# A change to a kernel

A Trainium2 kernel in Tile. Each change is traced through the code before it is run; then its result is given, and at the end why.

## The inputs

From the reference program:

~~~python
D_MODEL = 2048
BATCH = 1
SEQ = 512
DEPTH = 1
HEAD_DIM = 128
FOX_HEADS = 8
RET_HEADS = 8
FOX_WIDTH = FOX_HEADS * HEAD_DIM
RET_WIDTH = RET_HEADS * HEAD_DIM
N_BRANCH = 2
Q_BLOCK = 128
RET_CHUNK = 128
N_GROUPS = 4
EXPERTS_PER_GROUP = 8
N_EXPERTS = N_GROUPS * EXPERTS_PER_GROUP
TOP_K = 2
D_EXPERT = 512
EXPERT_BLOCK = 128
ROPE_BASE = 10000.0
EPS = 1e-6
IN_WIDTH = 3 * FOX_WIDTH + FOX_HEADS + 4 * RET_WIDTH + N_BRANCH * D_MODEL
kernel_name = 'fox_retnet_hier_moe_block'
_drawn_inputs = setup_inputs
def setup_inputs(seed: int = 0) -> dict:
    key = jax.random.key(seed)
    ks = jax.random.split(key, 20)
    f32 = jnp.float32
    nrm = lambda k, shape, scale: jax.random.normal(k, shape, f32) * scale
    x = jax.random.normal(ks[0], (BATCH, SEQ, D_MODEL), f32)
    offsets = jax.random.randint(ks[1], (BATCH, 1), 0, 1024, dtype=jnp.int32)
    positions = offsets + jnp.arange(SEQ, dtype=jnp.int32)[None, :]
    return {
        'x': x,
        'positions': positions,
        'norm_mix_w': 1.0 + nrm(ks[2], (DEPTH, D_MODEL), 0.02),
        'w_in': nrm(ks[3], (DEPTH, D_MODEL, IN_WIDTH), D_MODEL ** -0.5),
        'fox_b_f': 2.0 + nrm(ks[4], (DEPTH, FOX_HEADS), 0.1),
        'ret_gn_w': 1.0 + nrm(ks[5], (DEPTH, RET_WIDTH), 0.02),
        'w_branch': nrm(ks[6], (DEPTH, N_BRANCH, FOX_WIDTH, D_MODEL), FOX_WIDTH ** -0.5),
        'b_gate': nrm(ks[7], (DEPTH, N_BRANCH, D_MODEL), 0.01),
        'w_out': nrm(ks[8], (DEPTH, D_MODEL, D_MODEL), D_MODEL ** -0.5),
        'norm_ffn_w': 1.0 + nrm(ks[9], (DEPTH, D_MODEL), 0.02),
        'w_router_group': nrm(ks[10], (DEPTH, D_MODEL, N_GROUPS), D_MODEL ** -0.5),
        'b_router_group': nrm(ks[11], (DEPTH, N_GROUPS), 0.01),
        'w_router_expert': nrm(ks[12], (DEPTH, D_MODEL, N_EXPERTS), D_MODEL ** -0.5),
        'b_router_expert': nrm(ks[13], (DEPTH, N_EXPERTS), 0.01),
        'w1': nrm(ks[14], (DEPTH, N_EXPERTS, D_MODEL, D_EXPERT), D_MODEL ** -0.5),
        'w3': nrm(ks[15], (DEPTH, N_EXPERTS, D_MODEL, D_EXPERT), D_MODEL ** -0.5),
        'w2': nrm(ks[16], (DEPTH, N_EXPERTS, D_EXPERT, D_MODEL), D_EXPERT ** -0.5),
        'norm_final_w': 1.0 + nrm(ks[17], (D_MODEL,), 0.02),
    }
def setup_inputs(seed=0):
    import zlib
    import numpy as np
    out = dict(_drawn_inputs(seed))
    spreads = {}
    factors = {'ret_gn_w': 4.189,
     'b_gate': 8.0,
     'b_router_group': 22.255,
     'b_router_expert': 4.861,
     'norm_final_w': 7.997,
     'fox_b_f': 3.283,
     'norm_ffn_w': 3.441}
    for name, (base, spread) in spreads.items():
        noise = np.random.default_rng([zlib.crc32(name.encode()), seed]).standard_normal(out[name].shape)
        drawn = base * np.exp(spread * noise) if base else spread * noise
        out[name] = jnp.asarray(drawn.astype(out[name].dtype))
    for name, factor in factors.items():
        out[name] = (out[name] * factor).astype(out[name].dtype)
    return out
~~~

## The kernel

This version passes the check below.

~~~python
import math
from contextlib import ExitStack
import concourse.bass as bass
import concourse.tile as tile
from concourse import mybir
from concourse.bass import ds, IndirectOffsetOnAxis
from concourse.masks import make_identity
from concourse._compat import with_exitstack
F32 = mybir.dt.float32
F32R = mybir.dt.float32r
BF = mybir.dt.bfloat16
I32 = mybir.dt.int32
AF = mybir.ActivationFunctionType
OP = mybir.AluOpType
AX = mybir.AxisListType
PSUM = bass.MemoryType.PSUM
DRAM = bass.MemoryType.DRAM
P = 128
D = 2048
T = 512
NT = T // P
KT = D // P
H = 8
NG = 4
EPG = 8
NE = 32
DE = 512
SLOTS = 64
MAXBLK = 15
EPS = 1e-6
NEG = -1e30
ROPE_BASE = 10000.0
def units_a():
    u = []
    for q in range(2):
        u += [("fv", q, g) for g in range(4)]
        for h in range(4 * q, 4 * q + 4):
            u += [("fq", h, 0), ("fk", h, 0)]
    for q in range(2):
        u += [("rv", q, g) for g in range(4)]
        for h in range(4 * q, 4 * q + 4):
            u += [("rq", h, 0), ("rk", h, 0), ("rg", h, 0)]
    for j in range(KT):
        u += [("g0", j, 0), ("g1", j, 0)]
    u += [("br", j, 0) for j in range(KT)]
    for c in range(4):
        u += [("wo", c, g) for g in range(4)]
    return u
class Stream:
    def __init__(self, nc, raw, split):
        self.nc, self.raw, self.split = nc, raw, split
        self.src, self.cur, self.half = None, None, 2
    def first(self, src):
        self.cur, self.half = self.raw.tile([P, 2, 2048], F32, name="wraw"), 0
        self.src = src
    def unit(self, src_of=None):
        nc = self.nc
        if self.half == 2:
            self.cur, self.half = self.raw.tile([P, 2, 2048], F32, name="wraw"), 0
            nc.sync.dma_start(self.cur, src_of())
        w = self.cur[:, self.half, :]
        hi = self.split.tile([P, 2048], F32R, name="whi")
        lo = self.split.tile([P, 2048], F32R, name="wlo")
        n = 2048
        if self.src is not None:
            n = 512 if self.half == 0 else 2048
        for q in range(2048 // n):
            c = slice(q * n, (q + 1) * n)
            if self.src is not None:
                nc.sync.dma_start(w[:, c], self.src[:, self.half, c])
                if n < 2048:
                    self.fill(q)
            nc.scalar.copy(hi[:, c], w[:, c])
            nc.vector.tensor_sub(lo[:, c], w[:, c], hi[:, c].bitcast(F32))
        self.half += 1
        if self.half == 2:
            self.src = None
        return hi, lo
def bcast_rows(src, off, n):
    return bass.AP(tensor=src.tensor, offset=src.offset + off, ap=[[0, P], [1, n]])
def rsqrt(nc, pool, v, n):
    t = pool.tile([P, n], F32, name="rs_t")
    w = pool.tile([P, n], F32, name="rs_w")
    nc.vector.tensor_scalar(t.bitcast(I32), v.bitcast(I32), 1, None, op0=OP.logical_shift_right)
    nc.vector.tensor_scalar(w.bitcast(I32), t.bitcast(I32), -1.0, float(0x5F3759DF),
                            op0=OP.mult, op1=OP.add)
    for _ in range(3):
        if n == 1:
            nc.vector.scalar_tensor_tensor(t, w, v, w, op0=OP.mult, op1=OP.mult)
        else:
            nc.vector.tensor_mul(t, w, w)
            nc.vector.tensor_mul(t, t, v)
        nc.vector.tensor_scalar(t, t, -0.5, 1.5, op0=OP.mult, op1=OP.add)
        nc.vector.tensor_mul(w, w, t)
    return w
@with_exitstack
def hybrid_block(ctx, tc, a, out, dbg=None):
    nc = tc.nc
    dbg = dbg or {}
    order = units_a()
    pool = lambda name, bufs=1, **k: tc.tile_pool(name=name, bufs=bufs, **k)
    hold = lambda name, bufs=1, **k: ctx.enter_context(pool(name, bufs, **k))
    def dump(name, ap, sl=None):
        if name in dbg:
            dst = dbg[name] if sl is None else dbg[name][sl]
            nc.sync.dma_start(dst, ap)
    ctx.enter_context(tc.manual_schedule(engines={mybir.EngineType.SP}))
    consts = hold("consts")
    small = hold("small", 3)
    dram = hold("dram", 1, space=DRAM)
    raw = hold("raw", 2)
    split = hold("split", 2)
    stream = Stream(nc, raw, split)
    pos = [0]
    def unit(kind, i, g=0):
        assert order[pos[0]] == (kind, i, g), (order[pos[0]], kind, i, g)
        k = pos[0]
        pos[0] += 1
        if k == 0:
            stream.first(a["wA"][0].rearrange("p (u n) -> p u n", u=2))
        return stream.unit(lambda: a["wA"][k // 2].rearrange("p (u n) -> p u n", u=2))
    nmw = consts.tile([P, KT], F32, name="nmw")
    nc.sync.dma_start(nmw, a["norm_mix_w"])
    ident = consts.tile([P, P], F32, name="ident")
    make_identity(nc, ident)
    nfw = consts.tile([P, KT], F32, name="nfw")
    nc.gpsimd.dma_start(nfw, a["norm_ffn_w"])
    gates_d = [[dram.tile([P, T], F32, name=f"gate{n}_{j}") for j in range(KT)] for n in range(2)]
    c_d = dram.tile([H, T], F32, name="c_d")
    ybuf = dram.tile([2 * T, D], F32, name="ybuf")
    scL = ExitStack()
    xin = scL.enter_context(pool("xload", 3, side="right"))
    scX = ExitStack()
    xp = scX.enter_context(pool("xn", 1))
    xh = xp.tile([P, KT, T], F32R, name="xh")
    xl = xp.tile([P, KT, T], F32R, name="xl")
    scP = ExitStack()
    pj = scP.enter_context(pool("pj", 4, space=PSUM))
    psS = scP.enter_context(pool("psS", 2, space=PSUM))
    psT = scP.enter_context(pool("psT", 2, space=PSUM))
    scT = ExitStack()
    ca = scT.enter_context(pool("ca", 1, reuse_waits="tile"))
    at = scT.enter_context(pool("at", 2, reuse_waits="tile"))
    def work(name, shape=(P, T), dtype=F32):
        return at.tile(list(shape), dtype, name=name, tag="work", bufs=6)
    rcol = ca.tile([P, NT], F32, name="rcol")
    rrow = ca.tile([P, T], F32, name="rrow")
    xts = {}
    def load_x(g, part=None):
        if g not in xts:
            xts[g] = xin.tile([P, 4, T], F32, name="xt")
        xt = xts[g]
        parts = range(4) if part is None else (part,)
        nc.sync.dma_start(xt[:, parts[0]:parts[-1] + 1], a["xT"][:, 4 * g + parts[0]:4 * g + parts[-1] + 1])
        for kk in parts:
            k = 4 * g + kk
            nc.scalar.activation(xh[:, k], xt[:, kk], AF.Copy, scale=nmw[:, k:k + 1])
            nc.vector.scalar_tensor_tensor(xl[:, k], xt[:, kk], nmw[:, k:k + 1], xh[:, k].bitcast(F32),
                                           op0=OP.mult, op1=OP.subtract)
    stream.fill = lambda q: load_x(0, q)
    def inv_rms():
        ss = small.tile([P, NT], F32, name="ss4")
        for t in range(NT):
            xt = xin.tile([P, D], F32, name="xt")
            nc.sync.dma_start(xt, a["x"][t * P:(t + 1) * P])
            nc.scalar.activation(xt, xt, AF.Square, accum_out=ss[:, t:t + 1])
        nc.vector.tensor_scalar(ss, ss, 1.0 / D, EPS, op0=OP.mult, op1=OP.add)
        nc.vector.tensor_copy(rcol, rsqrt(nc, small, ss, NT))
        rr = psT.tile([P, NT, P], F32, name="pt")
        for t in range(NT):
            nc.tensor.matmul(rr[:, t], rcol[:, t:t + 1].to_broadcast([P, P]), ident, start=True, stop=True)
        nc.scalar.copy(rrow, rr.rearrange("p a b -> p (a b)"))
    def proj_T(kind, i):
        hi, lo = unit(kind, i)
        acc = pj.tile([P, T], F32, name="acc")
        for k in range(KT):
            wh, wl = hi[:, k * P:(k + 1) * P], lo[:, k * P:(k + 1) * P]
            nc.tensor.matmul(acc, wh, xh[:, k], start=(k == 0), stop=False)
            nc.tensor.matmul(acc, wh, xl[:, k], start=False, stop=False)
            nc.tensor.matmul(acc, wl, xh[:, k], start=False, stop=(k == KT - 1))
        return acc
    def proj_V(kind, q):
        v = [at.tile([P, T], F32, name="v", bufs=8) for _ in range(NT)]
        accs = [pj.tile([P, T], F32, name="acc") for _ in range(NT)]
        for g in range(4):
            if kind == "fv" and q == 0 and g:
                load_x(g)
            hi, lo = unit(kind, q, g)
            for t in range(NT):
                for kk in range(4):
                    k = 4 * g + kk
                    s = slice(t * P, (t + 1) * P)
                    wh, wl = hi[:, kk * T:(kk + 1) * T], lo[:, kk * T:(kk + 1) * T]
                    nc.tensor.matmul(accs[t], xh[:, k, s], wh, start=(k == 0), stop=False)
                    nc.tensor.matmul(accs[t], xh[:, k, s], wl, start=False, stop=False)
                    nc.tensor.matmul(accs[t], xl[:, k, s], wh, start=False, stop=(k == KT - 1))
        if kind == "fv" and q == 0:
            inv_rms()
        for t in range(NT):
            nc.scalar.activation(v[t], accs[t], AF.Copy, scale=rcol[:, t:t + 1])
        return v
    v = proj_V("fv", 0)
    cq = ca.tile([P, NT, H], F32, name="cq")
    def decay():
        wf = xin.tile([P, KT, H], F32, name="wf", bufs=1)
        nc.gpsimd.dma_start(wf, a["w_f"])
        wfs = xin.tile([P, KT, 40], F32R, name="wfs", bufs=1)
        zz = work("zz", (P, KT, 24))
        nc.vector.memset(zz, 0.0)
        nc.vector.tensor_copy(wfs[:, :, H:32], zz)
        nc.vector.tensor_copy(wfs[:, :, 0:H], wf)
        nc.vector.tensor_sub(wfs[:, :, 32:40], wf, wfs[:, :, 0:H].bitcast(F32))
        acc = pj.tile([P, T], F32, name="acc")
        for k in range(KT):
            nc.tensor.matmul(acc[:40], wfs[:, k], xh[:, k], start=(k == 0), stop=False)
            nc.tensor.matmul(acc[:40], wfs[:, k], xl[:, k], start=False, stop=(k == KT - 1))
        bf = ca.tile([H, 1], F32, name="bf")
        nc.gpsimd.dma_start(bf, a["fox_b_f"])
        z = work("z", (H, T))
        e = work("e", (H, T))
        m = work("m", (H, T))
        c = work("c", (H, T))
        nc.scalar.copy(e, acc[32:40])
        nc.vector.tensor_add(z, acc[0:H], e)
        nc.vector.tensor_mul(z, z, rrow[0:H])
        nc.vector.tensor_scalar_add(z, z, bf)
        nc.vector.scalar_tensor_tensor(e, z, -1.0, z, op0=OP.mult, op1=OP.max)
        nc.scalar.activation(e, e, AF.Exp, scale=-1.0)
        nc.scalar.activation(e, e, AF.Ln, bias=1.0)
        nc.vector.scalar_tensor_tensor(m, z, 0.0, e, op0=OP.min, op1=OP.subtract)
        nc.vector.memset(e, 1.0)
        nc.vector.tensor_tensor_scan(c, e, m, 0.0, op0=OP.mult, op1=OP.add)
        nc.gpsimd.dma_start(c_d, c)
        pt = psT.tile([P, 4, P], F32, name="pt")
        for t in range(NT):
            nc.tensor.transpose(pt[:, t, :H], c[:, t * P:(t + 1) * P], ident[:H, :H])
        nc.vector.tensor_copy(cq, pt[:, :, :H])
        dump("c", c)
    zero = at.tile([P, P], F32, name="zero", bufs=1)
    nc.gpsimd.memset(zero, 0.0)
    def fox_head(h, v):
        acc = proj_T("fq", h)
        qT = at.tile([P, T], F32, name="qT")
        nc.vector.scalar_tensor_tensor(qT, acc, 1.0 / math.sqrt(P), rrow, op0=OP.mult, op1=OP.mult)
        acc = proj_T("fk", h)
        kT = at.tile([P, T], F32, name="kT")
        nc.vector.tensor_mul(kT, acc, rrow)
        ck = at.tile([P, T], F32, name="ck", bufs=1)
        nc.gpsimd.dma_start(ck, bcast_rows(c_d, h * T, T))
        po = psT.tile([P, 4, P], F32, name="pt")
        hs = slice((h % 4) * P, (h % 4 + 1) * P)
        for t in range(NT):
            n = (t + 1) * P
            ts_ = slice(t * P, n)
            S = psS.tile([P, T], F32, name="S")
            nc.tensor.matmul(S[:, :n], qT[:, ts_], kT[:, :n], start=True, stop=True)
            s = work("s")
            nc.vector.scalar_tensor_tensor(s[:, :n], S[:, :n], cq[:, t, h:h + 1], ck[:, :n],
                                           op0=OP.add, op1=OP.subtract)
            nc.gpsimd.affine_select(s[:, ts_], s[:, ts_], pattern=[[-1, P]], compare_op=OP.is_ge,
                                    fill=NEG, base=0, channel_multiplier=1)
            mx = small.tile([P, 1], F32, name="mx")
            nc.vector.reduce_max(mx, s[:, :n], axis=AX.X)
            nm = small.tile([P, 1], F32, name="nm")
            nc.vector.tensor_scalar_mul(nm, mx, -1.0)
            sm = small.tile([P, 1], F32, name="sm")
            nc.scalar.activation(s[:, :n], s[:, :n], AF.Exp, bias=nm, accum_out=sm)
            rs = small.tile([P, 1], F32, name="rs")
            nc.vector.reciprocal(rs, sm)
            nc.vector.tensor_scalar_mul(s[:, :n], s[:, :n], rs)
            pp = psS.tile([P, T], F32, name="S")
            for j in range(t + 1):
                nc.tensor.transpose(pp[:, j * P:(j + 1) * P], s[:, j * P:(j + 1) * P], ident)
            pT = work("pT")
            nc.vector.tensor_copy(pT[:, :n], pp[:, :n])
            for j in range(t + 1):
                nc.tensor.matmul(po[:, t], v[j][:, hs], pT[:, j * P:(j + 1) * P],
                                 start=(j == 0), stop=(j == t))
        done = nc.scalar.copy(oT[h], po.rearrange("p a b -> p (a b)"))
        with tc.issue_after(done.ins):
            nc.scalar.dma_start(ybuf[h * P:(h + 1) * P].rearrange("p (a b) -> p a b", b=P),
                                zero[:, None, :].to_broadcast([P, D // P, P]))
    def rope_tables():
        cst = ca.tile([P, 2], F32, name="cst")
        nc.gpsimd.dma_start(cst, a["rope"])
        pi = work("pi", dtype=I32)
        nc.gpsimd.dma_start(pi, bcast_rows(a["positions"], 0, T))
        ang = work("ang")
        kk = work("kk")
        cos = ca.tile([P, T], F32, name="cos")
        sin = ca.tile([P, T], F32, name="sin")
        nc.vector.tensor_copy(ang, pi)
        nc.vector.tensor_scalar_mul(ang, ang, cst[:, 0:1])
        nc.vector.tensor_scalar(kk, ang, 1.0 / (2 * math.pi), 12582912.0, op0=OP.mult, op1=OP.add)
        nc.vector.tensor_scalar(kk, kk, 12582912.0, None, op0=OP.subtract)
        c1, c2 = 6.28125, 2029.0 / 2 ** 20
        for c in (c1, c2, 2 * math.pi - c1 - c2):
            nc.vector.scalar_tensor_tensor(ang, kk, -c, ang, op0=OP.mult, op1=OP.add)
        nc.vector.tensor_scalar(ang, ang, 3.1415925, -3.1415925, op0=OP.min, op1=OP.max)
        nc.scalar.activation(sin, ang, AF.Sin)
        nc.vector.tensor_scalar_mul(sin, sin, cst[:, 1:2])
        nc.vector.scalar_tensor_tensor(kk, ang, -1.0, ang, op0=OP.mult, op1=OP.max)
        nc.vector.tensor_scalar(kk, kk, -1.0, math.pi / 2, op0=OP.mult, op1=OP.add)
        nc.scalar.activation(cos, kk, AF.Sin)
        nc.vector.tensor_mul(cos, cos, rrow)
        nc.vector.tensor_mul(sin, sin, rrow)
        return cos, sin
    def rotate(acc, cos, sin, name):
        sw = work("sw")
        nc.scalar.copy(sw[0:64], acc[64:128])
        nc.scalar.copy(sw[64:128], acc[0:64])
        r = at.tile([P, T], F32, name=name)
        nc.vector.tensor_mul(r, acc, cos)
        nc.gpsimd.tensor_mul(sw, sw, sin)
        nc.vector.tensor_add(r, r, sw)
        return r
    def ret_head(h, v, cos, sin, gnw):
        qr = rotate(proj_T("rq", h), cos, sin, "qT")
        kr = rotate(proj_T("rk", h), cos, sin, "kT")
        acc = proj_T("rg", h)
        rg = work("rg")
        sg = work("sg")
        nc.vector.tensor_mul(rg, acc, rrow)
        nc.scalar.activation(sg, rg, AF.Sigmoid)
        nc.vector.tensor_mul(rg, rg, sg)
        dec = at.tile([P, T], F32, name="ck", bufs=1)
        nc.gpsimd.dma_start(dec, a["decay"][h])
        W = []
        for j in range(NT):
            n = T - j * P
            S = psS.tile([P, T], F32, name="S")
            nc.tensor.matmul(S[:, :n], kr[:, j * P:(j + 1) * P], qr[:, j * P:], start=True, stop=True)
            w = work(f"W{j}", (P, n))
            nc.vector.tensor_mul(w, S[:, :n], dec[:, :n])
            W.append(w)
        po = psT.tile([P, 4, P], F32, name="pt")
        hs = slice((h % 4) * P, (h % 4 + 1) * P)
        for t in range(NT):
            for j in range(t + 1):
                nc.tensor.matmul(po[:, t], W[j][:, (t - j) * P:(t - j + 1) * P], v[j][:, hs],
                                 start=(j == 0), stop=(j == t))
        st = small.tile([P, NT, 6], F32, name="st")
        mv = small.tile([P, NT, 2], F32, name="mv")
        for t in range(NT):
            nc.vector.bn_stats(st[:, t], po[:, t])
            nc.vector.bn_aggr(mv[:, t], st[:, t])
        ve = small.tile([P, NT], F32, name="ve")
        nc.vector.tensor_scalar(ve, mv[:, :, 1], EPS, None, op0=OP.add)
        r = rsqrt(nc, small, ve, NT)
        on = work("on", (P, NT, P))
        for t in range(NT):
            nc.vector.tensor_scalar(on[:, t], po[:, t], mv[:, t, 0:1], r[:, t:t + 1],
                                    op0=OP.subtract, op1=OP.mult)
        pp = psS.tile([P, T], F32, name="S")
        for t in range(NT):
            nc.tensor.transpose(pp[:, t * P:(t + 1) * P], on[:, t], ident)
        nc.vector.scalar_tensor_tensor(oT[H + h], pp, gnw[:, h:h + 1], rg, op0=OP.mult, op1=OP.mult)
    decay()
    scL.close()
    scA = ExitStack()
    o_pool = scA.enter_context(pool("oT", 1, side="right", reuse_waits="tile"))
    oT = [o_pool.tile([P, T], F32, name=f"oT{i}") for i in range(2 * H)]
    for q in range(2):
        if q:
            v = proj_V("fv", q)
        for h in range(4 * q, 4 * q + 4):
            fox_head(h, v)
    cos, sin = rope_tables()
    gnw = ca.tile([P, H], F32, name="gnw")
    nc.gpsimd.dma_start(gnw, a["ret_gn_w"])
    for q in range(2):
        v = proj_V("rv", q)
        for h in range(4 * q, 4 * q + 4):
            ret_head(h, v, cos, sin, gnw)
    bg = ca.tile([P, 2, KT], F32, name="bg")
    nc.gpsimd.dma_start(bg, a["b_gate"])
    for j in range(KT):
        for n in range(2):
            acc = proj_T(f"g{n}", j)
            g = work("gs")
            nc.vector.tensor_mul(g, acc, rrow)
            nc.scalar.activation(g, g, AF.Sigmoid, bias=bg[:, n, j:j + 1])
            nc.scalar.dma_start(gates_d[n][j], g)
    for i in range(2 * H):
        dump("oT", oT[i], i)
    scT.close()
    scX.close()
    scO = ExitStack()
    os_pool = scO.enter_context(pool("os", 1, reuse_waits="tile"))
    oh = [os_pool.tile([P, T], F32R, name=f"oh{i}") for i in range(2 * H)]
    ol = [os_pool.tile([P, T], F32R, name=f"ol{i}") for i in range(2 * H)]
    for i in range(2 * H):
        nc.scalar.copy(oh[i], oT[i])
        nc.vector.tensor_sub(ol[i], oT[i], oh[i].bitcast(F32))
    scA.close()
    scM = ExitStack()
    mp = scM.enter_context(pool("mT", 1, side="right", reuse_waits="tile"))
    mh = [mp.tile([P, T], F32R, name=f"mh{j}") for j in range(KT)]
    ml = [mp.tile([P, T], F32R, name=f"ml{j}") for j in range(KT)]
    with pool("mtmp", 2, reuse_waits="tile") as mt:
        for j in range(KT):
            hi, lo = unit("br", j)
            gs, bs = [], []
            for n in range(2):
                g = mt.tile([P, T], F32, name=f"g{n}")
                nc.gpsimd.dma_start(g, gates_d[n][j])
                gs.append(g)
                b = pj.tile([P, T], F32, name="acc")
                for k in range(H):
                    i = n * H + k
                    wh, wl = hi[:, i * P:(i + 1) * P], lo[:, i * P:(i + 1) * P]
                    nc.tensor.matmul(b, wh, oh[i], start=(k == 0), stop=False)
                    nc.tensor.matmul(b, wh, ol[i], start=False, stop=False)
                    nc.tensor.matmul(b, wl, oh[i], start=False, stop=(k == H - 1))
                bs.append(b)
            nc.vector.tensor_mul(gs[0], bs[0], gs[0])
            nc.vector.tensor_mul(gs[1], bs[1], gs[1])
            nc.vector.tensor_add(gs[0], gs[0], gs[1])
            nc.scalar.copy(mh[j], gs[0])
            nc.vector.tensor_sub(ml[j], gs[0], mh[j].bitcast(F32))
            dump("mT", gs[0], j)
    scO.close()
    if "stop_m" in dbg:
        scM.close(); scP.close(); return
    hp = hold("h3", 1, reuse_waits="tile")
    h3 = [hp.tile([P, NT, D], BF, name=f"h3_{i}") for i in range(3)]
    ssh = consts.tile([P, NT, 4], F32, name="ssh")
    lgT = consts.tile([P, NT, NG + NE], F32, name="lgT")
    NR = NG + NE
    with pool("wr", 1, reuse_waits="tile") as wrp, pool("ht", 2, reuse_waits="tile") as ht:
        wr = wrp.tile([P, KT, NR], F32, name="wr")
        nc.gpsimd.dma_start(wr, a["w_router"])
        wrs = wrp.tile([P, KT, 100], F32R, name="wrs")
        zr = ht.tile([P, KT, 28], F32, name="zr", tag="l1", bufs=1)
        nc.vector.memset(zr, 0.0)
        nc.vector.tensor_copy(wrs[:, :, NR:64], zr)
        nc.vector.tensor_copy(wrs[:, :, 0:NR], wr)
        nc.vector.tensor_sub(wrs[:, :, 64:100], wr, wrs[:, :, 0:NR].bitcast(F32))
        lg = psT.tile([P, T], F32, name="lg", tag="pt")
        for c in range(4):
            cs = slice(c * T, (c + 1) * T)
            accs = [pj.tile([P, T], F32, name="acc") for _ in range(NT)]
            hc = ht.tile([P, NT, T], F32, name="hc", bufs=1)
            nc.gpsimd.dma_start(hc, a["x"].rearrange("(t p) d -> p t d", p=P)[:, :, cs])
            for g in range(4):
                hi, lo = unit("wo", c, g)
                for t in range(NT):
                    for kk in range(4):
                        k = 4 * g + kk
                        s = slice(t * P, (t + 1) * P)
                        wh, wl = hi[:, kk * T:(kk + 1) * T], lo[:, kk * T:(kk + 1) * T]
                        nc.tensor.matmul(accs[t], mh[k][:, s], wh, start=(k == 0), stop=False)
                        nc.tensor.matmul(accs[t], mh[k][:, s], wl, start=False, stop=False)
                        nc.tensor.matmul(accs[t], ml[k][:, s], wh, start=False, stop=(k == KT - 1))
            for t in range(NT):
                nc.vector.tensor_add(hc[:, t], accs[t], hc[:, t])
                sq = ht.tile([P, T], BF, name="sq", bufs=1)
                nc.scalar.activation(sq, hc[:, t], AF.Square, accum_out=ssh[:, t, c:c + 1])
            for k in range(4):
                d = 4 * c + k
                pt = psS.tile([P, T], F32, name="S")
                for t in range(NT):
                    nc.tensor.transpose(pt[:, t * P:(t + 1) * P], hc[:, t, k * P:(k + 1) * P], ident)
                hh = ht.tile([P, T], F32R, name="hh")
                hl = ht.tile([P, T], F32R, name="hl")
                nc.scalar.activation(hh, pt, AF.Copy, scale=nfw[:, d:d + 1])
                nc.vector.scalar_tensor_tensor(hl, pt, nfw[:, d:d + 1], hh.bitcast(F32),
                                               op0=OP.mult, op1=OP.subtract)
                nc.tensor.matmul(lg[:100], wrs[:, d], hh, start=(d == 0), stop=False)
                nc.tensor.matmul(lg[:100], wrs[:, d], hl, start=False, stop=(d == KT - 1))
            for t in range(NT):
                dump("h", hc[:, t], (slice(t * P, (t + 1) * P), cs))
                nc.scalar.copy(h3[0][:, t, cs], hc[:, t])
                nc.gpsimd.tensor_sub(hc[:, t], hc[:, t], h3[0][:, t, cs])
                nc.scalar.copy(h3[1][:, t, cs], hc[:, t])
                nc.gpsimd.tensor_sub(h3[2][:, t, cs], hc[:, t], h3[1][:, t, cs])
        l1 = ht.tile([NR, T], F32, name="l1", bufs=1)
        nc.scalar.copy(l1, lg[64:100])
        nc.vector.tensor_add(l1, lg[:NR], l1)
        pt = psS.tile([P, T], F32, name="S")
        pv = pt.rearrange("p (a b) -> p a b", a=NT)
        for t in range(NT):
            nc.tensor.transpose(pv[:, t, :NR], l1[:, t * P:(t + 1) * P], ident[:NR, :NR])
        nc.vector.tensor_copy(lgT, pv[:, :, :NR])
    scM.close()
    scP.close()
    dump("lgT", lgT)
    if "stop_h" in dbg:
        return
    scC = ExitStack()
    rp = scC.enter_context(pool("route", 1, reuse_waits="tile"))
    ones = rp.tile([P, P], BF, name="ones")
    nc.gpsimd.memset(ones, 1.0)
    upper = rp.tile([P, P], BF, name="upper")
    nc.gpsimd.affine_select(upper, ones, pattern=[[1, P]], compare_op=OP.is_gt, fill=0.0, base=0,
                            channel_multiplier=-1)
    idb = rp.tile([P, P], BF, name="idb")
    nc.gpsimd.tensor_copy(idb, ident)
    fold = rp.tile([P, P], F32, name="fold")
    half = P // 2
    nc.vector.tensor_add(fold[:, :half], ident[:, :half], ident[:, half:])
    nc.vector.tensor_add(fold[:, half:], ident[:, :half], ident[:, half:])
    slot1 = rp.tile([P, 2, SLOTS], F32, name="slot1")
    nc.gpsimd.iota(slot1, pattern=[[0, 2], [1, SLOTS]], base=1, channel_multiplier=0,
                   allow_small_or_imprecise_dtypes=True)
    rev = rp.tile([P, EPG], F32, name="rev")
    nc.gpsimd.iota(rev, pattern=[[-1, EPG]], base=EPG, channel_multiplier=0,
                   allow_small_or_imprecise_dtypes=True)
    iota32 = rp.tile([P, NE], F32, name="iota32")
    nc.gpsimd.iota(iota32, pattern=[[1, NE]], base=0, channel_multiplier=0,
                   allow_small_or_imprecise_dtypes=True)
    br = rp.tile([P, NR], F32, name="br")
    nc.gpsimd.dma_start(br, bcast_rows(a["b_router"], 0, NR))
    tok2 = rp.tile([P, NT], F32, name="tok2")
    nc.gpsimd.iota(tok2, pattern=[[2 * P, NT]], base=0, channel_multiplier=0,
                   allow_small_or_imprecise_dtypes=True)
    par2 = rp.tile([P, NT], F32, name="par2")
    nc.gpsimd.iota(par2, pattern=[[0, NT]], base=0, channel_multiplier=2,
                   allow_small_or_imprecise_dtypes=True)
    aux = rp.tile([P, NT, 40], BF, name="aux")
    nc.gpsimd.memset(aux[:, :, 5:8], -4096.0)
    nc.gpsimd.tensor_copy(aux[:, :, 3], tok2)
    nc.gpsimd.tensor_copy(aux[:, :, 4], par2)
    def f(name, *shape):
        return rp.tile([P] + list(shape), F32, name=name)
    def b3(ap, *shape):
        return ap.to_broadcast([P] + list(shape))
    vh, L = f("vh", NT), f("L", NT, NR)
    nc.vector.reduce_sum(vh, ssh, axis=AX.X)
    nc.vector.tensor_scalar(vh, vh, 1.0 / D, EPS, op0=OP.mult, op1=OP.add)
    rh = rsqrt(nc, rp, vh, NT)
    nc.vector.tensor_mul(L, lgT, b3(rh[:, :, None], NT, NR))
    nc.vector.tensor_add(L, L, b3(br[:, None, :], NT, NR))
    def first_max(src, n, name):
        m, s, m2, oh = f(name + "m", NT), f(name + "s", NT, n), f(name + "n", NT), f(name + "o", NT, n)
        nc.vector.reduce_max(m, src, axis=AX.X)
        nc.vector.tensor_tensor(s, src, b3(m[:, :, None], NT, n), op=OP.is_equal)
        nc.vector.tensor_mul(s, s, b3(rev[:, None, :n], NT, n))
        nc.vector.reduce_max(m2, s, axis=AX.X)
        nc.vector.tensor_tensor(oh, s, b3(m2[:, :, None], NT, n), op=OP.is_equal)
        return m, oh
    gm, ohg = first_max(L[:, :, :NG], NG, "fmg_")
    sel, es, es2 = f("sel", NT, NG, EPG), f("es", NT, EPG), f("es2", NT, EPG)
    nc.vector.tensor_mul(sel, L[:, :, NG:].rearrange("p t (g j) -> p t g j", g=NG),
                         b3(ohg[:, :, :, None], NT, NG, EPG))
    nc.vector.reduce_sum(es, sel.rearrange("p t g j -> p t j g"), axis=AX.X)
    m1, oh1 = first_max(es, EPG, "fme_")
    nc.vector.scalar_tensor_tensor(es2, oh1, NEG, es, op0=OP.mult, op1=OP.add)
    _, oh2 = first_max(es2, EPG, "fmd_")
    A1 = f("A1", NT, NG, EPG)
    A = rp.tile([P, NT, NE], BF, name="A")
    A2 = aux[:, :, 8:40]
    ohg_b = b3(ohg[:, :, :, None], NT, NG, EPG)
    nc.vector.tensor_mul(A1, ohg_b, b3(oh1[:, :, None, :], NT, NG, EPG))
    nc.vector.tensor_mul(A2.rearrange("p t (g j) -> p t g j", g=NG), ohg_b,
                         b3(oh2[:, :, None, :], NT, NG, EPG))
    nc.vector.tensor_add(A, A1.rearrange("p t g j -> p t (g j)"), A2)
    psA = scC.enter_context(pool("psA", 2, space=PSUM))
    psG = scC.enter_context(pool("psG", 2, space=PSUM))
    psR = scC.enter_context(pool("psR", 2, space=PSUM))
    psY = scC.enter_context(pool("psY", 2, space=PSUM))
    rk = psY.tile([P, NT, NE], F32, name="rk", tag="y")
    for t in range(NT):
        for u in range(t):
            nc.tensor.matmul(rk[:, t], ones, A[:, u], start=(u == 0), stop=False)
        nc.tensor.matmul(rk[:, t], upper, A[:, t], start=(t == 0), stop=True)
    rank1 = f("rank1", NT, NE)
    nc.vector.scalar_tensor_tensor(rank1, rk, 1.0, A, op0=OP.add, op1=OP.mult)
    def split3(dst, src):
        r = f("s3", NT)
        nc.vector.tensor_copy(dst[:, :, 0], src)
        nc.vector.tensor_sub(r, src, dst[:, :, 0])
        nc.vector.tensor_copy(dst[:, :, 1], r)
        nc.vector.tensor_sub(dst[:, :, 2], r, dst[:, :, 1])
    split3(aux, rh)
    auxw = rp.tile([P, NT, 3], BF, name="auxw")
    cp = scC.enter_context(pool("cx", 2, reuse_waits="tile"))
    raw2 = scC.enter_context(pool("raw2", 1, reuse_waits="tile"))
    split2 = scC.enter_context(pool("split2", 1, reuse_waits="tile"))
    def prep(rsel, is2, eng, late=False):
        S = cp.tile([P, NT, P], BF, name="S")
        for t in range(NT):
            eng.tensor_scalar(S[:, t], slot1.rearrange("p a b -> p (a b)"), rsel[:, t:t + 1], None,
                              op0=OP.is_equal)
        ax = psY.tile([P, 40], F32, name="ax", tag="y")
        for t in range(NT):
            nc.tensor.matmul(ax, S[:, t], aux[:, t], start=(t == 0), stop=(t == NT - 1))
        rs = cp.tile([P, 1], F32, name="rs", bufs=3)
        nc.vector.reduce_sum(rs, ax[:, 0:3], axis=AX.X)
        xs = cp.tile([P, KT, 2, SLOTS], F32R, name="xs")
        for g in range(2):
            ks = slice(8 * g, 8 * g + 8)
            gp = psG.tile([P, 8, SLOTS], F32, name="gp")
            for d in range(8):
                for t in range(NT):
                    for i in range(3):
                        nc.tensor.matmul(gp[:, d], h3[i][:, t, (8 * g + d) * P:(8 * g + d + 1) * P],
                                         S[:, t, :SLOTS], start=(t == 0 and i == 0),
                                         stop=(t == NT - 1 and i == 2))
            xg = cp.tile([P, 8, SLOTS], F32, name="xg", bufs=1)
            nc.vector.tensor_mul(xg, gp, b3(nfw[:, ks, None], 8, SLOTS))
            nc.scalar.copy(xs[:, ks, 0], xg)
            nc.vector.tensor_sub(xs[:, ks, 1], xg, xs[:, ks, 0].bitcast(F32))
        if late:
            ws = psY.tile([P, 3], F32, name="ws", tag="y")
            for t in range(NT):
                nc.tensor.matmul(ws, S[:, t], auxw[:, t], start=(t == 0), stop=(t == NT - 1))
            wsl = cp.tile([P, 1], F32, name="wsl", bufs=1)
            nc.vector.reduce_sum(wsl, ws, axis=AX.X)
            sp = psR.tile([P, NT, P], F32, name="tr")
            for t in range(NT):
                nc.tensor.matmul(sp[:, t], S[:, t], idb, start=True, stop=True)
            sT = cp.tile([P, NT, P], F32R, name="sT", bufs=1)
            nc.scalar.copy(sT, sp)
            return xs, rs, (wsl, sT)
        ix = cp.tile([P, 1], F32, name="ix", bufs=3)
        idx = cp.tile([P, 1], I32, name="idx", bufs=3)
        nc.vector.reduce_sum(ix, ax[:, 3:6], axis=AX.X)
        nc.vector.scalar_tensor_tensor(idx, ix, 4096.0, is2(ax[:, 8:40]), op0=OP.add, op1=OP.add)
        return xs, rs, idx
    def gemm1(blk, unit):
        xs, rs, idx = blk
        res = []
        for n in range(2):
            acc = psA.tile([P, DE], F32, name="ab")
            for g in range(4):
                hi, lo = unit()
                for kk in range(4):
                    k = 4 * g + kk
                    st = xs[:, k].rearrange("p a b -> p (a b)")
                    nc.tensor.matmul(acc, st, hi[:, kk * DE:(kk + 1) * DE], start=(k == 0), stop=False)
                    nc.tensor.matmul(acc, st, lo[:, kk * DE:(kk + 1) * DE], start=False, stop=(k == KT - 1))
            sb = cp.tile([P, DE], F32, name=f"ab{n}", bufs=1)
            if n == 0:
                nc.scalar.activation(sb, acc, AF.Copy, scale=rs)
            else:
                nc.vector.tensor_scalar_mul(sb, acc, rs)
            tr = psR.tile([P, 4, P], F32, name="tr")
            for k in range(4):
                nc.tensor.matmul(tr[:, k], sb[:, k * P:(k + 1) * P], fold, start=True, stop=True)
            res.append(tr)
        sg = cp.tile([P, 4, SLOTS], F32, name="sg", bufs=1)
        nc.scalar.activation(sg, res[0][:, :, :SLOTS], AF.Silu)
        gg = cp.tile([P, 4, SLOTS], F32, name="gg", bufs=1)
        nc.vector.tensor_mul(gg, res[1][:, :, :SLOTS], sg)
        gs = cp.tile([P, 4, 2, SLOTS], F32R, name="gs")
        nc.scalar.copy(gs[:, :, 0], gg)
        last_ins.append(nc.vector.tensor_sub(gs[:, :, 1], gg, gs[:, :, 0].bitcast(F32)))
        return gs, idx
    last_ins = []
    def gemm2(blk, unit, late=False):
        gs, idx = blk
        if late:
            wsl, sT = idx
            ys = cp.tile([P, D], F32R, name="ys", bufs=1)
        else:
            ysb = cp.tile([SLOTS, D], F32, name="ysb", bufs=1)
        for c in range(4):
            hi, lo = unit()
            y = psY.tile([P, DE], F32, name="y")
            for k in range(4):
                st = gs[:, k].rearrange("p a b -> p (a b)")
                nc.tensor.matmul(y, st, hi[:, k * DE:(k + 1) * DE], start=(k == 0), stop=False)
                nc.tensor.matmul(y, st, lo[:, k * DE:(k + 1) * DE], start=False, stop=(k == 3))
            yt = cp.tile([SLOTS, DE], F32, name="yt")
            cs = slice(c * DE, (c + 1) * DE)
            if late:
                nc.scalar.activation(yt, y[SLOTS:], AF.Copy, scale=wsl[SLOTS:])
                nc.vector.scalar_tensor_tensor(yt, y[:SLOTS], wsl[:SLOTS], yt, op0=OP.mult, op1=OP.add)
                nc.scalar.copy(ys[:SLOTS, cs], yt)
                nc.vector.tensor_sub(ys[SLOTS:, cs], yt, ys[:SLOTS, cs].bitcast(F32))
            else:
                nc.scalar.copy(yt, y[SLOTS:])
                nc.vector.tensor_add(ysb[:, cs], y[:SLOTS], yt)
        if late:
            return sT, ys
        nc.gpsimd.indirect_dma_start(
            out=ybuf, out_offset=IndirectOffsetOnAxis(ap=idx[:SLOTS, :1], axis=0),
            in_=ysb, in_offset=None, bounds_check=2 * T - 1, oob_is_err=False)
    class Turn:
        def __init__(self, pools):
            self.pools, self.n = pools, {}
        def tile(self, *args, name, **kw):
            n = self.n[name] = self.n.get(name, -1) + 1
            return self.pools[n % len(self.pools)].tile(*args, name=name, **kw)
    stream.raw = Turn([raw, raw, raw2])
    stream.split = Turn([split, split, split2])
    def unit_of(e, first):
        left = iter([p for p in range(first, 6 if first else 4) for _ in range(2)])
        def nxt():
            p = next(left)
            return stream.unit(lambda: a["wM"][e, p].rearrange("p (u n) -> p u n", u=2))
        return nxt
    def prep_e(e):
        return prep(rank1[:, :, e], lambda c: c[:, e:e + 1], nc.gpsimd if e else nc.vector, e == NE - 1)
    def extra_blocks():
        cnt = psY.tile([P, NE], F32, name="cnt", tag="y")
        for t in range(NT):
            nc.tensor.matmul(cnt, ones, A[:, t], start=(t == 0), stop=(t == NT - 1))
        nb, gt, en, one = f("nb", NE), f("gt", NE), f("en", NE), f("one", NE)
        nc.vector.memset(one, 1.0)
        nc.vector.tensor_scalar(nb, cnt, float(SLOTS), None, op0=OP.is_gt)
        for i in range(2, T // SLOTS):
            nc.vector.tensor_scalar(gt, cnt, float(i * SLOTS), None, op0=OP.is_gt)
            nc.vector.tensor_add(nb, nb, gt)
        nc.vector.tensor_tensor_scan(en, one, nb, 0.0, op0=OP.mult, op1=OP.add)
        sta, it = f("sta", NE), f("it", 1)
        nc.vector.tensor_sub(sta, en, nb)
        nc.vector.memset(it, 0.0)
        nblk = rp.tile([P, 1], I32, name="nblk")
        nc.vector.tensor_copy(nblk, en[:, NE - 1:NE])
        eid = rp.tile([P, 1], I32, name="eid")
        return nblk, eid, sta, en, it
    def mixing():
        def softmax_parts(src, m, n, name):
            s, z = f(name + "x", NT, n), f(name + "z", NT)
            nc.vector.tensor_sub(s, src, b3(m[:, :, None], NT, n))
            nc.scalar.activation(s, s, AF.Exp)
            nc.vector.reduce_sum(z, s, axis=AX.X)
            nc.vector.reciprocal(z, z)
            return s, z
        _, pg = softmax_parts(L[:, :, :NG], gm, NG, "pg")
        pe, pz = softmax_parts(es, m1, EPG, "pe")
        nc.vector.tensor_mul(pe, pe, b3(pz[:, :, None], NT, EPG))
        wt, wsum, pt8 = f("wt", 2, NT), f("wsum", NT), f("pt8", NT, EPG)
        for n, oh in enumerate((oh1, oh2)):
            nc.vector.tensor_mul(pt8, pe, oh)
            nc.vector.reduce_sum(wt[:, n], pt8, axis=AX.X)
        nc.vector.tensor_add(wsum, wt[:, 0], wt[:, 1])
        nc.vector.reciprocal(wsum, wsum)
        nc.vector.tensor_mul(wsum, wsum, pg)
        for n in range(2):
            nc.vector.tensor_mul(wt[:, n], wt[:, n], wsum)
        wl, w2 = f("wl", NT), f("wl2", NT)
        nc.vector.tensor_mul(wl, wt[:, 0], A1.rearrange("p t g j -> p t (g j)")[:, :, NE - 1])
        nc.vector.tensor_mul(w2, wt[:, 1], A2[:, :, NE - 1])
        nc.vector.tensor_add(wl, wl, w2)
        split3(auxw, wl)
        return wt
    x0 = prep_e(0)
    prev = None
    for e in range(NE):
        cur = gemm1(x0, unit_of(e, 0))
        if e == 0:
            with tc.issue_after(last_ins[0].ins):
                nblk, eid, sta, en, it = extra_blocks()
                wtf = mixing()
        if e + 1 < NE:
            x0 = prep_e(e + 1)
        if e:
            gemm2(prev, unit_of(e - 1, 4))
        prev = cur
    sT, ys = gemm2(prev, unit_of(NE - 1, 4), True)
    fw = split.tile([P, D], F32, name="fw", tag="whi")
    nc.sync.dma_start(fw, bcast_rows(a["norm_final_w"], 0, D))
    yv = ybuf.rearrange("(t p k) d -> t p k d", p=P, k=2)
    def combine():
        for t in range(NT):
            yb = stream.raw.tile([P, 2, D], F32, name="wraw")
            nc.sync.dma_start(yb, yv[t])
            r = stream.split.tile([P, D], F32, name="wlo")
            ss = small.tile([P, 4], F32, name="ss4")
            for c in range(4):
                cs = slice(c * T, (c + 1) * T)
                pr = psY.tile([P, T], F32, name="y") if c % 2 else psA.tile([P, T], F32, name="ab")
                for i in range(3):
                    nc.tensor.matmul(pr, idb, h3[i][:, t, cs], start=(i == 0), stop=False)
                nc.tensor.matmul(pr, sT[:, t], ys[:, cs], start=False, stop=True)
                for n, base in ((0, pr), (1, r[:, cs])):
                    nc.vector.scalar_tensor_tensor(r[:, cs], yb[:, n, cs], wtf[:, n, t:t + 1], base,
                                                   op0=OP.mult, op1=OP.add)
                nc.scalar.activation(yb[:, 0, cs], r[:, cs], AF.Square, accum_out=ss[:, c:c + 1])
            v = small.tile([P, 1], F32, name="v1")
            nc.vector.reduce_sum(v, ss, axis=AX.X)
            nc.vector.tensor_scalar(v, v, 1.0 / D, EPS, op0=OP.mult, op1=OP.add)
            w = rsqrt(nc, small, v, 1)
            for c in range(2):
                cs = slice(c * D // 2, (c + 1) * D // 2)
                nc.vector.scalar_tensor_tensor(r[:, cs], r[:, cs], w, fw[:, cs], op0=OP.mult, op1=OP.mult)
                nc.scalar.dma_start(out[t * P:(t + 1) * P, cs], r[:, cs])
    combine()
    n_extra = nc.values_load(nblk[0:1, 0:1], min_val=0, max_val=MAXBLK)
    stream.raw, stream.split = raw2, split2
    with tc.If(n_extra > 0):
        with tc.For_i(0, n_extra, 1):
            ind, tmp, e1, base = f("ind", NE), f("tmp", NE), f("e1", 1), f("base", 1)
            nc.vector.tensor_scalar(ind, sta, it, None, op0=OP.is_le)
            nc.vector.tensor_scalar(tmp, en, it, None, op0=OP.is_gt)
            nc.vector.tensor_mul(ind, ind, tmp)
            nc.vector.tensor_mul(tmp, ind, iota32)
            nc.vector.reduce_sum(e1, tmp, axis=AX.X)
            nc.vector.tensor_copy(eid, e1)
            nc.vector.tensor_mul(tmp, ind, sta)
            nc.vector.reduce_sum(base, tmp, axis=AX.X)
            nc.vector.tensor_sub(base, it, base)
            nc.vector.tensor_scalar(base, base, 1.0, float(SLOTS), op0=OP.add, op1=OP.mult)
            rsel, tmp4 = f("rsel", NT), f("tmp4", NT, NE)
            nc.vector.tensor_mul(tmp4, rank1, b3(ind[:, None, :], NT, NE))
            nc.vector.reduce_sum(rsel, tmp4, axis=AX.X)
            nc.vector.tensor_scalar(rsel, rsel, base, None, op0=OP.subtract)
            nc.vector.tensor_scalar_add(it, it, 1.0)
            def is2(c):
                nc.vector.tensor_mul(tmp, c, ind)
                r = cp.tile([P, 1], F32, name="is2")
                nc.vector.reduce_sum(r, tmp, axis=AX.X)
                return r
            ev = nc.values_load(eid[0:1, 0:1], engines=[mybir.EngineType.SP], min_val=0, max_val=NE - 1)
            def unit_dyn(first):
                left = iter([p for p in range(first, 6 if first else 4) for _ in range(2)])
                def nxt():
                    p = next(left)
                    src = a["wM"][ds(ev, 1), p].rearrange("e p (u n) -> (e p) u n", u=2)
                    return stream.unit(lambda: src)
                return nxt
            gemm2(gemm1(prep(rsel, is2, nc.vector), unit_dyn(0)), unit_dyn(4))
        combine()
    scC.close()
def layout(i):
    import numpy as np
    c = np.ascontiguousarray
    w = {k: np.asarray(v) for k, v in i.items()}
    win = w["w_in"][0].reshape(KT, P, -1)
    off = {"fq": 0, "fk": 1024, "fv": 2048, "rq": 3080, "rk": 4104, "rv": 5128, "rg": 6152,
           "g0": 7176, "g1": 7176 + 2048}
    wb = w["w_branch"][0].reshape(2 * H, P, D)
    wo = w["w_out"][0].reshape(KT, P, D)
    order = units_a()
    wa = np.empty((len(order) // 2, P, 2, 2048), np.float32)
    for n, (kind, j, g) in enumerate(order):
        if kind in ("fv", "rv"):
            s = win[4 * g:4 * g + 4, :, off[kind] + 512 * j:off[kind] + 512 * (j + 1)]
        elif kind == "br":
            s = wb[:, :, 128 * j:128 * (j + 1)]
        elif kind == "wo":
            s = wo[4 * g:4 * g + 4, :, 512 * j:512 * (j + 1)]
        else:
            s = win[:, :, off[kind] + 128 * j:off[kind] + 128 * (j + 1)]
        wa[n // 2, :, n % 2] = s.transpose(1, 0, 2).reshape(P, 2048)
    wm = np.empty((NE, 6, P, 2, 2048), np.float32)
    for n, k in enumerate(("w1", "w3")):
        s = w[k][0].reshape(NE, 2, 2, 4, P, DE)
        wm[:, 2 * n:2 * n + 2] = s.transpose(0, 1, 4, 2, 3, 5).reshape(NE, 2, P, 2, 2048)
    s = w["w2"][0].reshape(NE, 4, P, 2, 2, 512)
    wm[:, 4:6] = s.transpose(0, 3, 2, 4, 1, 5).reshape(NE, 2, P, 2, 2048)
    half = P // 2
    inv = ROPE_BASE ** (-np.arange(half) / half)
    rope = np.stack([np.tile(inv, 2), np.repeat([-1.0, 1.0], half)], 1).astype(np.float32)
    lg = np.log1p(-(2.0 ** (-5.0 - np.arange(H))))
    df = np.arange(T)[None, :] - np.arange(P)[:, None]
    dec = np.where(df >= 0, np.exp(np.maximum(df, 0) * lg[:, None, None]) / math.sqrt(P), 0.0)
    return {
        "x": c(w["x"][0]), "positions": c(w["positions"]), "norm_mix_w": c(w["norm_mix_w"].reshape(KT, P).T),
        "xT": c(w["x"][0].T.reshape(KT, P, T).transpose(1, 0, 2)),
        "wA": wa.reshape(-1, P, 4096), "wM": wm.reshape(NE, 6, P, 4096),
        "w_f": c(win[:, :, 3072:3080].transpose(1, 0, 2)), "fox_b_f": c(w["fox_b_f"].reshape(H, 1)),
        "ret_gn_w": c(w["ret_gn_w"].reshape(H, P).T),
        "b_gate": c(w["b_gate"].reshape(2, KT, P).transpose(2, 0, 1)),
        "norm_ffn_w": c(w["norm_ffn_w"].reshape(KT, P).T),
        "w_router": c(np.concatenate([w["w_router_group"][0], w["w_router_expert"][0]], 1)
                      .reshape(KT, P, NG + NE).transpose(1, 0, 2)),
        "b_router": c(np.concatenate([w["b_router_group"], w["b_router_expert"]], 1)),
        "norm_final_w": c(w["norm_final_w"].reshape(1, D)),
        "rope": rope, "decay": c(dec.astype(np.float32)),
    }
def kernel(**inputs):
    import concourse.bacc as _bacc
    import concourse.tile as _tile
    from concourse import mybir as _mybir
    from concourse.bass_utils import run_bass_kernel_spmd as _run
    nc = _bacc.Bacc("TRN2", target_bir_lowering=False, num_devices=1)
    arrays, args = {}, {}
    for name, v in layout(inputs).items():
        arrays[f"in_{name}_dram"] = v
        args[name] = nc.dram_tensor(f"in_{name}_dram", v.shape, _mybir.dt.from_np(v.dtype),
                                    kind="ExternalInput").ap()
    out = nc.dram_tensor("out_0_dram", (T, D), F32, kind="ExternalOutput").ap()
    with _tile.TileContext(nc) as tc:
        hybrid_block(tc, args, out)
    r = _run(nc, [arrays], core_ids=[0])
    return r.results[0]["out_0_dram"].reshape(1, T, D)
~~~

## The check

Each version is built for the chip and then run in the instruction-level simulator with its race detector on. The run must end, and the outputs must be finite and agree with the reference within bounds. A version can fail by a data race, a semaphore race, a deadlock, NaN or inf, wrong values, a read of memory that it has not written, or a refusal by the build. The simulator fills memory that was never written with NaN and refuses most reads of bytes that still belong to an earlier tile. Tile gives a tile its slot at its first write; tiles of one tag take their slots in the order in which the code first writes them, while other ready work may be reordered; a deadlock over slots is found when the kernel is built.

## Change 1, to the kernel above

~~~diff
--- before.py
+++ after.py
@@ -740,6 +740,8 @@
     x0 = prep_e(0)
     prev = None
     for e in range(NE):
+        if e == NE - 1:
+            gemm2(prev, unit_of(e - 1, 4))
         cur = gemm1(x0, unit_of(e, 0))
         if e == 0:
             with tc.issue_after(last_ins[0].ins):
@@ -747,38 +749,45 @@
                 wtf = mixing()
         if e + 1 < NE:
             x0 = prep_e(e + 1)
-        if e:
+        if 0 < e < NE - 1:
             gemm2(prev, unit_of(e - 1, 4))
         prev = cur
     sT, ys = gemm2(prev, unit_of(NE - 1, 4), True)
     fw = split.tile([P, D], F32, name="fw", tag="whi")
-    nc.sync.dma_start(fw, bcast_rows(a["norm_final_w"], 0, D))
     yv = ybuf.rearrange("(t p k) d -> t p k d", p=P, k=2)
-    def combine():
+    def combine(first=False):
         for t in range(NT):
             yb = stream.raw.tile([P, 2, D], F32, name="wraw")
             nc.sync.dma_start(yb, yv[t])
+            if first and t == 1:
+                nc.sync.dma_start(fw, bcast_rows(a["norm_final_w"], 0, D))
             r = stream.split.tile([P, D], F32, name="wlo")
+            dg = cp.tile([P, P], F32, name="dg", tag="yt")
+            nc.gpsimd.tensor_scalar_mul(dg, ident, wtf[:, 1, t:t + 1])
             ss = small.tile([P, 4], F32, name="ss4")
             for c in range(4):
                 cs = slice(c * T, (c + 1) * T)
                 pr = psY.tile([P, T], F32, name="y") if c % 2 else psA.tile([P, T], F32, name="ab")
                 for i in range(3):
                     nc.tensor.matmul(pr, idb, h3[i][:, t, cs], start=(i == 0), stop=False)
+                nc.tensor.matmul(pr, dg, yb[:, 1, cs], start=False, stop=False)
                 nc.tensor.matmul(pr, sT[:, t], ys[:, cs], start=False, stop=True)
-                for n, base in ((0, pr), (1, r[:, cs])):
-                    nc.vector.scalar_tensor_tensor(r[:, cs], yb[:, n, cs], wtf[:, n, t:t + 1], base,
-                                                   op0=OP.mult, op1=OP.add)
-                nc.scalar.activation(yb[:, 0, cs], r[:, cs], AF.Square, accum_out=ss[:, c:c + 1])
+                nc.vector.scalar_tensor_tensor(r[:, cs], yb[:, 0, cs], wtf[:, 0, t:t + 1], pr,
+                                               op0=OP.mult, op1=OP.add)
+                nc.scalar.activation(pr, r[:, cs], AF.Square, accum_out=ss[:, c:c + 1])
             v = small.tile([P, 1], F32, name="v1")
             nc.vector.reduce_sum(v, ss, axis=AX.X)
             nc.vector.tensor_scalar(v, v, 1.0 / D, EPS, op0=OP.mult, op1=OP.add)
             w = rsqrt(nc, small, v, 1)
             for c in range(2):
                 cs = slice(c * D // 2, (c + 1) * D // 2)
-                nc.vector.scalar_tensor_tensor(r[:, cs], r[:, cs], w, fw[:, cs], op0=OP.mult, op1=OP.mult)
+                if c:
+                    nc.vector.scalar_tensor_tensor(r[:, cs], r[:, cs], w, fw[:, cs], op0=OP.mult, op1=OP.mult)
+                else:
+                    nc.scalar.activation(r[:, cs], r[:, cs], AF.Copy, scale=w)
+                    nc.gpsimd.tensor_mul(r[:, cs], r[:, cs], fw[:, cs])
                 nc.scalar.dma_start(out[t * P:(t + 1) * P, cs], r[:, cs])
-    combine()
+    combine(True)
     n_extra = nc.values_load(nblk[0:1, 0:1], min_val=0, max_val=MAXBLK)
     stream.raw, stream.split = raw2, split2
     with tc.If(n_extra > 0):
@@ -874,7 +883,7 @@
         args[name] = nc.dram_tensor(f"in_{name}_dram", v.shape, _mybir.dt.from_np(v.dtype),
                                     kind="ExternalInput").ap()
     out = nc.dram_tensor("out_0_dram", (T, D), F32, kind="ExternalOutput").ap()
-    with _tile.TileContext(nc) as tc:
+    with _tile.TileContext(nc, schedule_with_timeline_sim=True) as tc:
         hybrid_block(tc, args, out)
     r = _run(nc, [arrays], core_ids=[0])
     return r.results[0]["out_0_dram"].reshape(1, T, D)
~~~

### Trace

1. The diff, hunk by hunk.
- Expert loop: at `e == NE - 1`, `gemm2(prev, unit_of(e - 1, 4))` moves ahead of `gemm1`. The guard on the later call becomes `0 < e < NE - 1`. Touches the order of weight units on `raw`/`split`/`raw2`/`split2`, tags `gs`, `yt`, `ysb`, `y`, and the scatter into `ybuf`.
- `fw`: the DMA right after its `tile()` call is removed. A new one sits in `combine(first)`, under `if first and t == 1`. Touches tag `whi` of `split`.
- New `dg` [128,128] F32 in `cp`, tag `yt`, written by GpSimd.
- New matmul of `dg` with `yb[:, 1, cs]` in the `pr` group. The two vector steps become one.
- The Square output goes to `pr` (PSUM) instead of `yb[:, 0, cs]`.
- The half c = 0 of the final scaling moves to ScalarE plus GpSimd.
- `combine(True)`, and `schedule_with_timeline_sim=True` on the context.

2. Expert loop by hand. At e = 0: `gemm1`, then `prep_e(1)`, no `gemm2`. At e = 1: `gemm1(1)`, `prep_e(2)`, `gemm2(0)`. At e = 15: `gemm1(15)`, `prep_e(16)`, `gemm2(14)`. At e = 30: `gemm1(30)`, `prep_e(31)` with `late`, `gemm2(29)`, `prev` = block 30. At e = 31: `gemm2(30)` first, then `gemm1(31)`; the guard `0 < 31 < 31` is false, so block 30 is not run twice. After the loop `gemm2(prev, ..., True)` uses block 31. Every block runs exactly once.

3. Is a half-consumed weight pair left when the order swaps? `unit_of(e, 4)` hands out p = 4, 4, 5, 5, and `unit_of(e, 0)` hands out 0, 0, 1, 1, 2, 2, 3, 3. `gemm2` draws 4 units and `gemm1` draws 8, both even, so `half` is 2 at each boundary and `src_of()` is called with the right p. Closed by `left = iter([p for p in range(first, 6 if first else 4) for _ in range(2)])`.

4. Tags across the swap. `gs` has 2 buffers: block 30 holds one, and block 31 takes the one block 29 released after `gemm2(29)`. Block 30's readers now come earlier, which loosens the slot. The tuple of block 31 carries `(wsl, sT)`, each with one buffer and one writer, made in `prep_e(31)` before both GEMMs. Nothing newly written between those and the final `gemm2` shares their tags. No cycle is seen.

5. `dg` in tag `yt`. The tag's largest tile is `[SLOTS, DE]` F32, 2048 bytes per partition; `dg` needs 512, so no space is added. Four `dg` tiles per `combine` rotate through 2 slots, each released after its four matmuls. At t = 2 the slot of t = 0 is wanted, whose readers depend only on earlier writes. The writer is `nc.gpsimd.tensor_scalar_mul(dg, ident, wtf[:, 1, t:t + 1])`: `ident`, `wtf` and `dg` are all SBUF, so the Trainium skill's page on GPSIMD, which bars that engine from PSUM, is not violated. `wtf` comes from `mixing()` at e = 0. Closes.

6. The new matmul. `out = lhsT.T @ rhs` with a diagonal `dg` gives wt2[p] * yb[p, 1, :], the former second term. Both operands are F32; the output is 512 fp32 columns, one bank. Flags: the first `idb` matmul has `start=(i == 0)`, the new one has neither start nor stop, and the `sT` one stops. The open groups lie in separate PSUM tiles. Could zero times something non-finite in another row spoil a column? `ybuf` has 1024 rows; `fox_head` zeroes 128 rows for each of 8 heads, all 1024, and scattered rows are finite. Closes.

7. Square into `pr`. The vector instruction reads `pr` and writes `r[:, cs]`; ScalarE then reads `r[:, cs]` and writes `pr` in F32. ScalarE depends on the vector result, which orders the bank accesses, and Tile's dependency tracking supplies the wait. The Trainium skill's PSUM page allows ScalarE writes of 4-byte dtypes. The next group in that bank begins with start. Closes.

8. Final scaling. At c = 0: ScalarE scales `r[:, 0:1024]` by `w`, GpSimd multiplies by `fw[:, 0:1024]` in SBUF, and the DMA follows as a read of `r`. At c = 1: the vector engine does `r[:, 1024:2048]` with `fw[:, 1024:2048]`. Engines and memories are legal. Both halves read `fw`, so who writes `fw` before the first read?

9. `fw` by trips, with `combine(True)`. Trip t = 0: `yb` DMA, then `if first and t == 1:` is false, so no `fw` DMA; `r`, `dg`, matmuls, `rsqrt`; then `nc.gpsimd.tensor_mul(r[:, cs], r[:, cs], fw[:, cs])` and the c = 1 `scalar_tensor_tensor(..., fw[:, cs], ...)` read all 2048 columns. Trip t = 1: `yb` DMA, and only now `nc.sync.dma_start(fw, bcast_rows(a["norm_final_w"], 0, D))`.

10. Is there another writer of `fw`? The diff removes the only one, the `-` line after `fw = split.tile([P, D], F32, name="fw", tag="whi")`. `yv` is a view and `combine` is the only user. So the t = 0 reads precede every write in program order. Dependencies follow program order: the t = 1 DMA becomes a write after those reads and waits for them, so scheduling cannot lift it ahead of them. Timeline scheduling cannot turn a write after read into a read after write.

11. What the t = 0 read meets. `fw` has tag `whi`, whose slots held weight halves from earlier GEMMs, and a tile gains its slot only at its first write. At t = 0 `fw` has no written bytes: the read finds either unowned memory or bytes of an earlier `whi` tile, which the simulator refuses. Were the bytes let through, rows 0 to 127 would be scaled by weight data and values would be wrong. A builder that waits for a slot that is only granted at a later write could instead report a stuck schedule; the printed lines do not settle that.

12. Trips t = 1 to 3 and the later `combine()` in the `If` read `fw` after the DMA and are sound. They do not help t = 0. What `schedule_with_timeline_sim` does is not printed.

13. Weighing. The expert swap, `dg`, the extra accumulation and the Square into PSUM all close. The read of `fw` at t = 0 before its DMA at t = 1 is certain on every schedule. The forecast is a refused read of a tile that has not been written, with a stuck schedule at the build as the lesser alternative.

Verdict before the run: it reads memory that it has not written, or goes out of bounds (chance of passing: 3 in 100).

### Result

The version read memory that it had not written, or went out of bounds.

~~~text
RuntimeError: Attempt to read data for sbuf tensor fw_22709 (id: 2472) accessed memory that's potentially conflicting with
  - whi_22653 (line 685, id: 2462)
~~~

## Trying a fix

Steps 9 and 11 found it. The refused tensor is `fw_22709` (id 2472); the conflicting owner is `whi_22653` (line 685, id 2462). The repair must write `fw` before its first reads; trip t = 0, after the `yb` load, keeps the intended DMA order.

~~~diff
--- before.py
+++ after.py
@@ -760,5 +760,5 @@
             yb = stream.raw.tile([P, 2, D], F32, name="wraw")
             nc.sync.dma_start(yb, yv[t])
-            if first and t == 1:
+            if first and t == 0:
                 nc.sync.dma_start(fw, bcast_rows(a["norm_final_w"], 0, D))
             r = stream.split.tile([P, D], F32, name="wlo")
~~~

`fw` is now written once, behind the first `yb` load and before both halves read it; those reads must wait for its DMA. Its slot needs only an earlier `whi` tile's readers, all ahead of `combine`, so no cycle appears. The number of tiles is unchanged. What remains is a fault the refused read hid: the fp32 `dg` matmul, the Square into `pr`, or the new scheduling mode. The first two were traced as sound, so passing is likely. Chance of passing: 88 in 100.

The patched version passed the check.

The run confirms that loading `fw` at t = 0 cures the fault; no chip run was made. "keeps the intended DMA order" holds only in part: the change issued the `fw` load behind the `yb` loads of t = 0 and t = 1, the patch behind the first alone, so that part of the delay is given up. The other hunks passed together; none was tested alone.

## Why change 1 failed

The deciding rule comes from the check's text: a tile gets its slot at its first write, and the simulator refuses most reads of bytes that still belong to an earlier tile. Before the change, the unconditional `nc.sync.dma_start(fw, bcast_rows(a["norm_final_w"], 0, D))` ahead of `combine()` put the write before every read.

The result on a chip would be wrong too (not run): by the code, nothing loads the norm weights before the first 128 output rows are scaled, so stale bytes would multiply them; only the later `combine()` under `n_extra > 0`, when it runs, would rewrite those rows.

The trace in hindsight. The forecast was right, and steps 9 to 11, which decided it, hold. The failing run settles the doubt in step 11 about a stuck schedule: the build completed and the read was refused. The failing run also bears out step 4's "No cycle is seen", since it got past the build. Step 12 rightly says that what `schedule_with_timeline_sim` does is not printed; the patched version passed with it in place.

To carry over. When a load is moved into a loop under a condition on the trip, check that every read of the tile, in that trip or an earlier one, still has a write of it ahead, above all when its tag reuses slots that held other data.
